# A change to a kernel

A Trainium2 kernel in raw Bass. Each change is traced through the code before it is run; then its result is given, and at the end why.

## The inputs

From the reference program:

~~~python
D_MODEL = 1024
BATCH = 1
SEQ = 512
DEPTH = 1
DEC_BATCH = 8
DEC_SEQ = 8
PAST_LEN = 2048
PAGE_SIZE = 128
N_HEADS_A = 8
HEAD_DIM_A = 64
ROT_DIM = HEAD_DIM_A // 4
ROPE_THETA = 500000.0
N_HEADS_IDX = 4
IDX_DIM = 64
IDX_W_SCALE = (N_HEADS_IDX * IDX_DIM) ** -0.5
TOPK_MAX = 256
Q_BLOCK = 128
N_HEADS_B = 4
KEY_DIM_B = 128
VAL_DIM_B = 128
CHUNK_B = 16
WIDTH_A = N_HEADS_A * HEAD_DIM_A
WIDTH_B = N_HEADS_B * VAL_DIM_B
KEYW_B = N_HEADS_B * KEY_DIM_B
D_FF = ((8 * D_MODEL // 3 + 127) // 128) * 128
EPS = 1e-6
IN_SIZES = (WIDTH_A, WIDTH_A, WIDTH_A, N_HEADS_IDX * IDX_DIM, IDX_DIM, N_HEADS_IDX, KEYW_B, KEYW_B, WIDTH_B, WIDTH_B, D_MODEL, D_MODEL)
IN_OFFSETS = tuple(int(o) for o in np.cumsum(IN_SIZES)[:-1])
N_IN = int(sum(IN_SIZES))
kernel_name = 'dsa_hgrn2_gated_macaron_step'
~~~

The reference program's inputs, by name, type and shape:

~~~text
x_prompt: float32 [1, 512, 1024]
x_sample: float32 [8, 8, 1024]
cache_k: float32 [1, 160, 128, 8, 64]
cache_v: float32 [1, 160, 128, 8, 64]
cache_idx_k: float32 [1, 160, 128, 64]
state_hgrn: float32 [1, 8, 4, 128, 128]
page_table: int32 [8, 16]
ffn1_norm: float32 [1, 1024]
ffn1_w_gate: float32 [1, 1024, 2816]
ffn1_w_up: float32 [1, 1024, 2816]
ffn1_w_down: float32 [1, 2816, 1024]
mix_norm: float32 [1, 1024]
w_in: float32 [1, 1024, 5956]
q_norm: float32 [1, 64]
k_norm: float32 [1, 64]
hgrn_lb: float32 [2, 512]
hgrn_o_norm: float32 [1, 128]
w_proj_attn: float32 [1, 512, 1024]
w_proj_hgrn: float32 [1, 512, 1024]
w_out: float32 [1, 1024, 1024]
ffn2_norm: float32 [1, 1024]
ffn2_w_gate: float32 [1, 1024, 2816]
ffn2_w_up: float32 [1, 1024, 2816]
ffn2_w_down: float32 [1, 2816, 1024]
~~~

## The kernel

This version passes the check below. Parts that the changes do not touch are left out, as marked.

~~~python
from contextlib import ExitStack
import numpy as np
import concourse.bass as bass
from concourse import mybir
F32 = mybir.dt.float32
F32R = mybir.dt.float32r
BF16 = mybir.dt.bfloat16
I32 = mybir.dt.int32
ALU = mybir.AluOpType
ACT = mybir.ActivationFunctionType
AX_X = mybir.AxisListType.X
P = 128
D = 1024
SEQ = 512
NB, NQ = 8, 8
NS = NB * NQ
T = NS + SEQ
HT = T // 2
PAST, PAGE = 2048, 128
NPG = PAST // PAGE
HA, DH = 8, 64
HI, DI = 4, 64
ROT = DH // 4
HR = ROT // 2
TOPK = 256
TOPK_P = min(TOPK, SEQ // 4)
TOPK_S = min(TOPK, (PAST + NQ) // 4)
HB, KD, VD = 4, 128, 128
# ... lines 29 to 36 left out
NT = 1 + SEQ // P
TILE_AT = [0] + [NS + P * i for i in range(SEQ // P)]
IDX_SCALE = float((HI * DI) ** -0.5)
UNIT = 16 * P
# ... lines 41 to 47 stand in the diff
    units = []
    def ffn(f):
        gate, up, down = f"ffn{f}_w_gate", f"ffn{f}_w_up", f"ffn{f}_w_down"
# ... lines 51 to 63 left out
    for i, (at, n) in enumerate(TOKEN_COLS):
# ... lines 65 to 82 left out
TOKEN_COLS = [(OIQ, 256), (OIK, DI + HI), (OK_, 256), (OK_ + 256, 256), (OQ, 256), (OV, 256),
              (OQ + 256, 256), (OV + 256, 256)]
NTOK = len(TOKEN_COLS)
# ... lines 86 to 92 left out
C_ID, C_ONE = 0, P
C_COS = C_ONE + P
C_SIN = C_COS + NT * HR
C_OWN = C_SIN + NT * HR
# ... lines 97 to 101 left out
C_END = C_ROW + 2
PG16 = NB * NPG // 8
PG4 = NB * NPG // 4
LEVELS = [0, 1, 2, 4, 8, 16, 32, 64]
# ... lines 106 to 118 left out
    for at in (0, NS):
# ... lines 120 to 138 left out
def build(nc, w, out):
    units = weight_units(w)
    U = len(units)
    at_unit = {(kind, i): u for u, (kind, i, _, _) in enumerate(units)}
# ... lines 143 to 145 left out
    with ExitStack() as ctx:
# ... lines 147 to 159 left out
        ps = ctx.enter_context(nc.psum_tensor("ps", [P, 8, 512], F32))
        flat = ps[:, :, :].rearrange("p b n -> p (b n)")
        cst, _ = sb("cst", [P, C_END])
        lmask, _ = sb("lmask", [P, len(LEVELS) * P], I32)
        gains, _ = sb("gains", [P, 3, DC])
        gain_q, _ = sb("gain_q", [P, 2, DH])
        bound, _ = sb("bound", [P, 2, HB])
        gain_o, _ = sb("gain_o", [P, 1])
        lbs, _ = sb("lbs", [P, 2, HB])
        page_row, _ = sb("page_row", [P, PG16], I32)
        kv_row, _ = sb("kv_row", [P, PG4], I32)
        rows_b, _ = sb("rows_b", [P, 4 * P], BF16)
        ident_b, _ = sb("ident_b", [P, P], BF16)
        n_at = place[0]
        n_hi, _ = sb("n_hi", [P, DC, T], F32R)
        n_lo, _ = sb("n_lo", [P, DC, T], F32R)
        raw_at = place[0]
        raw, _ = sb("raw", [P, NRAW, UNIT])
        w_lo, _ = sb("w_lo", [P, NRAW, UNIT], F32R, at=raw_at)
        w_hi, _ = sb("w_hi", [P, NW, UNIT], F32R)
        small, _ = sb("small", [P, 96])
        stat, _ = sb("stat", [P, 24])
        eps_col = small[:, 63:64]
        rms, _ = sb("rms", [P, T])
        rms_tok, _ = sb("rms_tok", [P, 2, NT])
        x_at = place[0]
        xT, _ = sb("xT", [P, DC, T])
        qT, e = sb("qT", [P, 4, T], at=x_at)
        kT, _ = sb("kT", [P, 4, T], at=e)
# ... lines 189 to 196 left out
        yout, _ = sb("yout", [P, NT, D], at=e)
        xin, _ = sb("xin", [P, NT, D], at=free_at)
        stage, e = sb("stage", [P, 2, NT, 256], at=free_at)
# ... lines 200 to 204 left out
        bias_p, e = sb("bias_p", [P, 128 + 256 + 384 + 512], BF16, at=bias_p_at)
# ... lines 206 to 230 left out
        g_head, e = sb("g_head", [P, 3, HT], at=e)
        assert e <= mix_at + 75008
        v_own, e = sb("v_own", [NS, 2, NB, VD], at=bias_at - 4 * (256 + 384 + 512))
# ... lines 234 to 237 left out
        GATES_AT = (6, 0, 2, 4)
# ... lines 239 to 246 left out
        g_ring, _ = sb("g_ring", [P, 2, 2 * T], at=v_at)
        g_last, _ = sb("g_last", [P, 2 * T], at=a_end)
# ... lines 249 to 254 left out
        listed, _ = sb("listed", [P, TOPK_S], at=e)
        prob_p, e = sb("prob_p", [P, 2, SEQ], at=kpT_at)
# ... lines 257 to 272 left out
        gates, e = sb("gates", [P, 8, 2, T], at=e)
# ... lines 274 to 277 left out
        assert e <= free_at + 41472
        ident = cst[:, C_ID:C_ID + P]
# ... lines 280 to 294 stand in the diff
            return g_last[:, :] if n == 7 else g_ring[:, n % 2, :]
# ... lines 296 to 318 left out
        TURNS, TURNS_OF = [], [[] for _ in range(NTOK)]
        for i, (at, n) in enumerate(TOKEN_COLS):
# ... lines 321 to 351 left out
        S = sem
# ... lines 353 to 355 left out
            def link(ins):
                count[0] += 1
                ins.then_inc(chain, 1)
                eng.wait_ge(chain, count[0])
# ... lines 360 to 362 left out
        def cols(t):
            return slice(TILE_AT[t], TILE_AT[t] + rows(t))
# ... lines 365 to 372 left out
        X_IN = (32, 16, 16, 16)
# ... lines 374 to 378 left out
        def _(sp):
            def load_unit(u):
                if u >= NRAW:
                    sp.wait_ge(S("unit_done"), u - NRAW + 1)
                for at, k, n, src in units[u][3]:
                    dst = raw[:, u % NRAW, at:at + k * n].rearrange("p (k n) -> p k n", k=k)
                    sp.dma_start(dst, src).then_inc(S(f"w_landed{u % NRAW}"), 16)
            sp.dma_start(cst[:, 0:C_COS], w["cst"][:, 0:C_COS]).then_inc(S("cst_in"), 16)
            sp.dma_start(xin[0:NS, 0, :], w["x_sample"].rearrange("b q d -> (b q) d")).then_inc(S("quarter_in0"), 16)
            for m in range(4):
                sp.dma_start(xin[:, 1:NT, 256 * m:256 * m + 256], w["x_prompt"][0].rearrange("(t p) d -> p t d", p=P)
                             [:, :, 256 * m:256 * m + 256]).then_inc(S(f"quarter_in{m}"), 16)
# ... lines 391 to 393 left out
            sp.dma_start(cst[:, C_COS:], w["cst"][:, C_COS:]).then_inc(S("small_in"), 16)
# ... lines 395 to 401 left out
            def store_piece(i):
                sp.wait_ge(S("gate_out"), i + 1)
                at = i % 4 * HT
# ... lines 405 to 415 stand in the diff
            pool.memset(eps_col, EPS).then_inc(S("eps_in"), 1)
            done = [0]
            def lows(last):
                while done[0] <= min(last, U - 1):
                    u = done[0]
                    n = units[u][2]
                    pool.wait_ge(S("w_hi_done"), u + 1)
                    for at in range(0, n, 512):
# ... lines 424 to 439 stand in the diff
                pair, n = m // 8, m % 8
# ... lines 441 to 456 left out
            def attention_pages():
                pool.wait_ge(S("o_gated"), HB)
                pool.wait_ge(S("o_sq_used"), HB)
# ... lines 460 to 463 left out
                pool.wait_ge(S("page_rows"), 1)
# ... lines 465 to 484 stand in the diff
                for m in range(K_RING, K_RING + 9):
# ... lines 486 to 488 left out
                for pair in range(1, 4):
# ... lines 490 to 492 left out
                    for n in range(1, 8):
# ... lines 494 to 497 left out
                        if pair == 3 and n == 3:
# ... lines 499 to 511 stand in the diff
                else:
# ... lines 513 to 531 left out
            def feature_scales(g):
                for r in range(3):
                    lows(at_unit["feat", 3 * g + r] + 1)
                    for a in range(2):
# ... lines 536 to 538 left out
                        pool.tensor_tensor(z, z, rms[:, :], ALU.mult).then_inc(S("feat_scaled"), 1)
# ... lines 540 to 543 left out
            def decays(g):
                for L in range(1, len(LEVELS)):
                    for a in range(2):
# ... lines 547 to 550 left out
                            pool.wait_ge(S(f"decayed{a}"), 2 * (7 * g + L - 1))
# ... lines 552 to 559 stand in the diff
            state_load(0)
# ... lines 561 to 570 stand in the diff
        def _(act):
            done = [0]
            def split(last):
                while done[0] <= min(last, U - 1):
                    u = done[0]
                    n = units[u][2]
                    act.wait_ge(S(f"w_landed{u % NRAW}"), landed(u))
                    if u >= NW:
                        act.wait_ge(S("unit_done"), u - NW + 1)
                    act.activation(w_hi[:, u % NW, :n], raw[:, u % NRAW, :n], ACT.Copy).then_inc(S("w_hi_done"), 1)
                    done[0] += 1
            def halved(k, c):
                act.wait_ge(S("x_version"), NORM_BASE[k] + c + 1)
                act.activation(n_hi[:, c, :], xT[:, c, :], ACT.Copy, scale=gains[:, k, c:c + 1]).then_inc(S("n_hi_done"), 1)
# ... lines 585 to 591 left out
            def norm(k):
# ... lines 593 to 595 left out
                act.activation(halves(rms[:, :]), bank_pair(SS_BANK[k]), ACT.Sqrt, scale=1.0 / D,
                               bias=eps_col).then_inc(S("rms_done"), 1)
# ... lines 598 to 630 left out
            def token_major():
# ... lines 632 to 634 left out
                for i in range(2):
                    first, n = i * HI * DI, TOKEN_COLS[i][1]
                    for t in range(NT):
                        ins = act.activation(stage[:, i, t, :n], ps[:, t, first:first + n], ACT.Copy,
                                             scale=rms_tok[:, 1, t:t + 1])
# ... lines 640 to 644 left out
                for i in range(2, NTOK):
# ... lines 646 to 663 left out
                    if i in NORMED:
                        act.wait_ge(S("qk_ss"), NORMED.index(i) + 1)
                        act.activation(small[:, 20:40], small[:, 0:20], ACT.Sqrt, scale=1.0 / DH,
                                       bias=eps_col).then_inc(S("qk_rms"), 1)
# ... lines 668 to 671 left out
            def turn_copies(turns):
                for m in turns:
                    n, dst, _ = TURNS[m]
# ... lines 675 to 679 left out
            def index():
# ... lines 681 to 685 left out
                def prompt(m):
                    width = P * (2 + m // 4)
# ... lines 688 to 718 left out
            def features(g):
# ... lines 720 to 743 left out
                for r in range(3):
# ... lines 745 to 748 left out
                    for a in range(2):
                        act.activation(halves((key, query, out_gate)[r][:, 2 * g + a, :]), bank_pair(4 * ((r + 1) % 2) + 2 * a),
                                       ACT.Copy).then_inc(S("feat_raw"), 1)
                    split(u + 2)
                    shaped(r)
            def gate_out(i):
                n = i // 4
                if i % 4 == 3:
# ... lines 757 to 767 stand in the diff
            def block_out(g, a, L):
# ... lines 769 to 772 left out
                for n in range(P // (2 * b)):
# ... lines 774 to 799 stand in the diff
                    act.activation(k_rows[0:NS, a, 0, :], ps[0:NS, 6 + a, 0:KD], ACT.Copy).then_inc(S("k_rows_done"), 1)
                if g:
# ... lines 802 to 809 stand in the diff
                    act.wait_ge(S("state_done"), 4 * h + 4)
                    act.dma_start(out[5][0, 0, h], state[:, a, 1, :]).then_inc(S(f"state_out{a}"), 16)
                    act.wait_ge(S("o_out"), h + 1)
                    act.activation(query[:, h, :], oT[:, h, :], ACT.Square).then_inc(S("o_sq_done"), 1)
            def output_norm():
                act.wait_ge(S("o_sq_used"), HB)
                act.activation(halves(o_rms[:, :]), bank_pair(0), ACT.Sqrt, scale=1.0 / VD,
                               bias=eps_col).then_inc(S("o_rms_done"), 1)
            def prompt_attention():
                def turned(m):
                    width = P * (1 + m // 4)
                    act.wait_ge(S("pp_turned"), m + 1)
                    if m:
                        act.wait_ge(S("pv_done"), m)
                    act.activation(probT_p[:, :, :, :].rearrange("p e s q -> p e (s q)")[:, :, 0:width],
                                   ps[:, 4:6, 0:width], ACT.Copy).then_inc(S("ppT_done"), 1)
                gate_out(IN_HEADS)
# ... lines 827 to 849 stand in the diff
                            act.wait_ge(S(f"state_s_out{b}"), 32)
# ... lines 851 to 853 left out
            def sample_attention():
                def keys(g):
                    for m in range(4 * g, 4 * g + 4, 2):
# ... lines 857 to 859 left out
                        act.activation(kpT[:, m % KPT, :], ps[:, KP_BANK[m % 2], :], ACT.Copy).then_inc(S("kpT_even"), 1)
                def probabilities(pair):
# ... lines 862 to 864 left out
                    for half in range(2):
                        part = slice(HALF_S * half, HALF_S * half + HALF_S)
                        act.activation(prob[:, part], flat[:, part], ACT.Exp, scale=DH ** -0.5, bias=stat[:, 9:10],
                                       accum_out=stat[:, 10 + half:11 + half]).then_inc(S(f"sp_exp{half}"), 1)
                    act.activation(prob[:, PAST:], ps[:, 6, 0:NS], ACT.Exp, scale=DH ** -0.5, bias=stat[:, 9:10],
                                   accum_out=stat[:, 12:13]).then_inc(S("sp_exp"), 1)
                def turned(pair):
                    for j in (0, 2, 4):
                        act.wait_ge(S("sp_turned"), 5 * pair + j + 1)
# ... lines 874 to 880 stand in the diff
                            ins = act.activation(probT_new[:, :], ps[0:NS, 4, 0:P], ACT.Copy)
# ... lines 882 to 891 left out
            def projections():
# ... lines 893 to 900 stand in the diff
                    split(at_unit["out", g] + 1)
# ... lines 902 to 925 left out
            for m in range(2):
                act.wait_ge(S(f"stored{m}"), 16 * sum(len(stores(v)) for v in range(m, NTOK, 2)))
# ... lines 928 to 935 left out
            for g in range(DC // 2):
                if g == 0:
# ... lines 938 to 946 stand in the diff
            act.dma_start(xT[:, :, :].rearrange("p c t -> p (c t)"), scratch_x).then_inc(S("x_back"), 16)
# ... lines 948 to 953 left out
        def _(dve):
# ... lines 955 to 1069 left out
            def index():
# ... lines 1071 to 1081 left out
                for m in range(12):
                    t, h = 2 + m // 4, m % 4
                    width = P * t
# ... lines 1085 to 1102 left out
                dve.tensor_tensor(score_s[NS:P, HALF_S:], newsc[NS:P, 1, 0:NQ], cst[NS:P, C_NEW:C_NEW + NQ],
# ... lines 1104 to 1107 left out
            searches = [(score_p[:, SCORE_AT[t]:SCORE_AT[t] + P * t], TOPK_P, P) for t in range(2, NT)]
            searches.append((score_s[:, :], TOPK_S, P))
# ... lines 1110 to 1116 stand in the diff
                    if n < k // 8:
                        if taken[0] < 2 * PROMPT_ROUNDS:
# ... lines 1119 to 1131 left out
            def biases():
# ... lines 1133 to 1135 left out
                dve.tensor_scalar(bias_p[:, P:], score_p[:, :], TAKEN, -BIG, ALU.not_equal,
                                  ALU.mult).then_inc(S("prompt_biased"), 1)
# ... lines 1138 to 1155 left out
            def whole_rounds():
                dve.memset(small[:, 82:83], TAKEN)
                link(dve.tensor_scalar(whole[:, :], score_s[:, :], small[:, 81:82], None, ALU.is_lt))
                link(dve.copy_predicated(kept_s[:, :], whole[:, :], small[:, 82:83].to_broadcast([P, HALF_S + NQ])))
            def last_round():
                link(dve.match_replace(kept_s[:, :], small[:, 88:96], kept_s[:, :], TAKEN))
# ... lines 1162 to 1187 left out
            def heads(g):
                def level_out(a, L):
# ... lines 1190 to 1192 left out
                    m, mine, bank = lmask[:, L * P:(L + 1) * P], att[:, a, :, :], ps[:, 4 + a, :]
# ... lines 1194 to 1210 left out
                for L in range(1, len(LEVELS)):
                    for a in range(2):
# ... lines 1213 to 1226 left out
                        if h == 0 and L == 1:
                            take(EARLY)
                        if L - 1 < ACT_LEVEL:
                            level_out(a, L - 1)
                for a in range(2):
                    h = 2 * g + a
                    dve.wait_ge(S(f"level_done{a}"), 8 * g + 8)
                    dve.wait_ge(S(f"decayed{a}"), 14 * (g + 1))
# ... lines 1235 to 1240 stand in the diff
                        dve.wait_ge(S("state_added"), 4 * h + i + 1)
# ... lines 1242 to 1250 left out
                        else:
                            dve.tensor_copy(state[:, a, 0, :], ps[:, 2, 0:VD]).then_inc(S("state_done"), 1)
                for a in range(2):
# ... lines 1254 to 1257 left out
                    dve.wait_ge(S("head_read"), h + 1)
# ... lines 1259 to 1273 left out
            def prompt_attention():
                def scaled(m):
                    width = P * (1 + m // 4)
                    st = 8 * (m % 2)
# ... lines 1278 to 1283 left out
                def collect(m):
                    t, hp = 1 + m // 4, m % 4
                    dve.wait_ge(S("pv_done"), m + 1)
                    dve.tensor_copy(aT[:, hp, cols(t)], ps[:, 6, 0:P]).then_inc(S("pa_out"), 1)
                for m in range(STEPS):
                    width = P * (1 + m // 4)
                    st = 8 * (m % 2)
# ... lines 1291 to 1315 stand in the diff
                    if m == 13:
# ... lines 1317 to 1331 left out
            def sample_attention():
# ... lines 1333 to 1339 left out
                def maxima_of(pair, at, first, banks):
                    dve.wait_ge(S("kp_used"), 8 * pair + 2 * (first + banks))
# ... lines 1342 to 1344 left out
                def maxima(pair):
# ... lines 1346 to 1349 left out
                    dve.tensor_scalar(stat[:, 9:10], stat[:, 8:9], -DH ** -0.5, None, ALU.mult).then_inc(S("sp_max"), 1)
                def inverse(pair):
# ... lines 1352 to 1356 left out
                    link(dve.tensor_reduce(stat[:, 14:15], stat[:, 10:13], AX_X, ALU.add))
                    link(dve.reciprocal(stat[:, 15:16], stat[:, 14:15]))
                def turned(pair):
                    for j in (1, 3):
                        dve.wait_ge(S("sp_turned"), 5 * pair + j + 1)
# ... lines 1362 to 1368 stand in the diff
                    if pair:
                        dve.wait_ge(S("o_rows_turned"), pair)
                    dve.tensor_scalar(o_rows[:, :, :], ps[:, 7, 0:2 * P].rearrange("p (r n) -> p r n", r=2),
                                      stat[:, 15:16], None, ALU.mult).then_inc(S("o_rows_done"), 1)
# ... lines 1373 to 1383 left out
                def a_split(part):
                    dve.wait_ge(S("kp_used"), 32)
                    link(dve.tensor_copy(a_hi[:, :, part], aT[:, :, part]))
                    dve.tensor_tensor(a_lo[:, :, part], aT[:, :, part], a_hi[:, :, part].bitcast(F32),
                                      ALU.subtract).then_inc(S("a_split"), 1)
# ... lines 1389 to 1481 left out
        def _(pe):
# ... lines 1483 to 1659 left out
            def index():
# ... lines 1661 to 1675 left out
                def dots(ph):
                    pe.wait_ge(S("ipT_done"), 4 * ph + 4)
                    if ph:
                        pe.wait_ge(S("rel_done"), 2 * ph)
                    else:
                        pe.wait_ge(S("iq_both"), 16)
                        pe.wait_ge(S("weigh_done"), 1)
                    for i in range(4):
                        for e in range(2):
                            ins = pe.matmul(ps[32 * i:32 * i + 32, 2 + e, :], iq_s[DI * e:DI * e + DI, 4 * (ph % 2) + i, :],
                                            ipT[DI * e:DI * e + DI, (4 * ph + i) % 8, :], start=True, stop=True)
                    ins.then_inc(S("dots_done"), 1)
# ... lines 1688 to 1725 left out
            def features(g):
# ... lines 1727 to 1734 left out
                for r in range(3):
                    u = at_unit["feat", 3 * g + r]
                    hi, lo = unit(u)
                    if r == 0 and g == 0:
                        pe.wait_ge(S("turned_out"), len(TURNS))
                        pe.wait_ge(S("stage_done"), NTOK)
                    if r == 0 and g:
                        pe.wait_ge(S("feat_raw"), 6)
                    if r == 1:
                        pe.wait_ge(S("stage_done"), i + 1)
                    if r == 2:
                        pe.wait_ge(S("feat_raw"), 6 * g + 2)
                    for a in range(2):
                        for k in range(DC):
                            at = k * 256 + a * P
                            for t in range(2):
                                ins = product(ps[:, 4 * ((r + 1) % 2) + 2 * a + t, 0:HT], hi[:, at:at + P], lo[:, at:at + P],
                                              n_hi[:, k, t * HT:(t + 1) * HT], n_lo[:, k, t * HT:(t + 1) * HT],
                                              k == 0, k == DC - 1)
                    ins.then_inc(S("unit_done"), 1)
# ... lines 1755 to 1764 stand in the diff
                                  n_hi[:, k, t * HT:(t + 1) * HT], n_lo[:, k, t * HT:(t + 1) * HT],
                                  k == 0, k == DC - 1)
                if part[-1] == 1:
                    ins.then_inc(S("unit_done" if i % 4 == 3 else "gate_half"), 1)
            def heads(g):
# ... lines 1770 to 1773 left out
                else:
                    pe.wait_ge(S("feat_ready"), 2)
# ... lines 1776 to 1782 stand in the diff
                        if L:
                            pe.wait_ge(S(f"level_in{a}"), 8 * g + L)
                            pe.wait_ge(S(f"level_out{a}"), 8 * g + L)
                        if L == 0:
                            pe.matmul(ps[0:NS, 6 + a, 0:NS], key[:, h, 0:NS], query[:, h, 0:NS], start=True, stop=True)
                            for t in range(1, NT):
                                ins = pe.matmul(ps[:, 4 + a, P * (t - 1):P * t], key[:, h, cols(t)], query[:, h, cols(t)],
                                                start=True, stop=True)
                        else:
                            if LEVELS[L] < NQ:
                                pe.matmul(ps[0:NS, 6 + a, 0:NS // 2], k_lev[:, a, 0:NS], right_half(q_lev[:, a, 0:NS], L),
                                          start=True, stop=True)
                            for t in range(1, NT):
# ... lines 1796 to 1802 stand in the diff
                    for t in range(NT):
                        dst = ps[0:NS, 6 + a, 0:KD] if t == 0 else ps[:, 4 + a, P * (t - 1):P * t]
                        ins = pe.transpose(dst, k_lev[:, a, cols(t)], ident)
                    ins.then_inc(S("k_turned"), 1)
# ... lines 1807 to 1819 stand in the diff
                            pe.wait_ge(S("state_done"), 4 * h + i - 1)
                        pe.matmul(ps[:, 2 + i % 2, 0:VD], k_rows[:, a, i + 1, :], v[i + 1], start=True,
# ... lines 1822 to 1832 stand in the diff
                        ins = pe.matmul(o_s[:, NQ * b:NQ * b + NQ], state_s[:, a, b, :], q_lev[:, a, NQ * b:NQ * b + NQ],
                                        start=False, stop=b == NB - 1)
                    ins.then_inc(S("o_summed"), 1)
                    pe.wait_ge(S("v_own_done"), h + 1)
                    pe.wait_ge(S("k_rows_done"), 2 * g + 2)
                    if a:
                        pe.wait_ge(S("state_done"), 4 * h + 4)
                    for m in range(2):
                        ins = pe.matmul(ps[:, 2 + m if a else 5 + 2 * m, :], k_rows[0:NS, a, 0, :],
                                        v_own[:, a, 4 * m:4 * m + 4, :], start=True, stop=True)
# ... lines 1843 to 1849 stand in the diff
                        ins = pe.matmul(ps[32 * h:32 * h + 32, t, 0:HT], ones[:, 0:32],
                                        query[:, h, t * HT:(t + 1) * HT], start=True, stop=True)
                    ins.then_inc(S("o_sq_used"), 1)
            def o_spread(h):
# ... lines 1854 to 1856 left out
                for t in range(2):
                    ins = pe.matmul(ps[:, 6 + t, 0:HT], ones[32 * h:32 * h + 1, :],
                                    o_rms[32 * h:32 * h + 1, t * HT:(t + 1) * HT], start=True, stop=True)
                ins.then_inc(S("o_spread"), 1)
            def prompt_attention():
# ... lines 1862 to 1875 stand in the diff
                    pe.wait_ge(S("pp_done"), m + 1)
                    if m:
                        pe.wait_ge(S("ppT_done"), m)
                    for e in range(2):
                        for s in range(t):
                            ins = pe.transpose(ps[:, 4 + e, s * P:(s + 1) * P], prob_p[:, e, s * P:(s + 1) * P], ident)
                    ins.then_inc(S("pp_turned"), 1)
                def values(m):
                    t, hp = 1 + m // 4, m % 4
                    pe.wait_ge(S("ppT_done"), m + 1)
                    if m:
                        pe.wait_ge(S("pa_out"), m)
                    for s in range(t):
                        for e in range(2):
                            ins = pe.matmul(ps[64 * e:64 * e + 64, 6, 0:P], v_tok[:, s, DH * (2 * hp + e):DH * (2 * hp + e + 1)],
                                            probT_p[:, e, s, :], start=s == 0, stop=s == t - 1)
                    ins.then_inc(S("pv_done"), 1)
                pe.wait_ge(S("o_out"), HB)
# ... lines 1894 to 1908 stand in the diff
                values(STEPS - 1)
            def sample_attention():
                pe.wait_ge(S("q_blk_done"), 1)
                pe.wait_ge(S("pa_out"), 16)
                pe.wait_ge(S("gate_out"), 4 * HA)
# ... lines 1914 to 1924 left out
                def dots(pair, n):
                    kc, par, g = n // 2, n % 2, 8 * pair + n
                    if n == 0 and pair:
                        pe.wait_ge(S("sp_exp"), pair)
                        pe.wait_ge(S("sp_exp1"), pair)
                    if par == 0:
                        mine = slice(NS * (kc // 2), NS * (kc // 2) + NS)
                        pe.matmul(ps[:, kc, :], rows_b[mine, pair * P:(pair + 1) * P],
                                  bias_s[mine, 512 * (kc % 2):512 * (kc % 2) + 512],
                                  start=True, stop=False, skip_group_check=True)
                    pe.wait_ge(S("kpT_even"), 2 * g + 2)
                    pe.wait_ge(S("kpT_odd"), 2 * g + 2)
                    for hp in range(4):
                        ins = pe.matmul(ps[32 * hp:32 * hp + 32, kc, :], q_blk[:, pair, hp, par, :],
                                        kpT[:, (4 * g + hp) % KPT, :], start=False, stop=par == 1, skip_group_check=True)
                    ins.then_inc(S("kp_used"), 1)
# ... lines 1941 to 2116 left out
~~~

## The check

Each version is built for the chip and then run in the instruction-level simulator with its race detector on. The run must end, and the outputs must be finite and agree with the reference within bounds. A version can fail by a data race, a semaphore race, a deadlock, NaN or inf, wrong values, a read of memory that it has not written, or a refusal by the build. The simulator fills memory that was never written with NaN and refuses most reads of bytes that still belong to an earlier tile.

## Change 1, to the kernel above

~~~diff
--- before.py
+++ after.py
@@ -41,7 +41,7 @@
 N_IDX = HI * DI + DI + HI
 NRAW, NW = 3, 2
 def gate_quarter(n):
-    return (3, 2, 0, 1)[n // 2]
+    return (n // 2 + 3) % 4
 def weight_units(w):
     def cols(name, rows, at, n):
         return w[name][rows[0]:rows[1], at:at + n].rearrange("(k p) n -> p k n", p=P)
@@ -280,15 +280,28 @@
         ones = cst[:, C_ONE:C_ONE + P]
         scratch_g = nc.dram_tensor("scratch_g", (8, P, 2 * T), F32, kind="Internal").ap()
         scratch_x = nc.dram_tensor("scratch_x", (P, DC * T), F32, kind="Internal").ap()
-        IN_HEADS = 16
-        UNITS_IN_HEADS = IN_HEADS // 4
+        IN_HEADS = 2 * HB
         STEPS = 2 * HA
-        def head_bank(i):
-            return i % 4 if i // 4 % 2 == 0 else (1, 6, 1, 0)[i % 4]
+        NARROW = HA
+        def pieces_of_step(m):
+            if m < NARROW:
+                return [IN_HEADS + 2 + 2 * m, IN_HEADS + 3 + 2 * m]
+            i = IN_HEADS + 2 + NARROW + m
+            return [i] if i < PIECES else []
+        def gate_bank(i):
+            if i < IN_HEADS:
+                return i % 4
+            if i == IN_HEADS:
+                return 6
+            return 3 if i % 2 == 0 and i < IN_HEADS + 2 + 2 * NARROW else 7
+        def score_banks(m):
+            if m < NARROW:
+                return ps[:, 2 * (m % 2), :].rearrange("p (e w) -> p e w", e=2)
+            return ps[:, 2 * (m % 2):2 * (m % 2) + 2, :]
         PIECES = 4 * HA
         def g_piece(i):
             n, at = i // 4, i % 4 * HT
-            return g_head[:, i % 3, :] if i < IN_HEADS else g_out(n)[:, at:at + HT]
+            return g_head[:, i % 3, :] if i < 2 * HB else g_out(n)[:, at:at + HT]
         def g_home(n):
             return scratch_g[2 * gate_quarter(n) + n % 2]
         def g_out(n):
@@ -405,11 +418,11 @@
                 sp.dma_start(g_home(i // 4)[:, at:at + HT], g_piece(i)).then_inc(S(f"head_stored{i % 3}"), 16)
             for u in range(NRAW, U):
                 n = u - NRAW - at_unit["gate", 0]
-                if 0 <= n < UNITS_IN_HEADS:
+                if n in (0, 1):
                     for i in range(4 * n, 4 * n + 3):
                         store_piece(i)
                 load_unit(u)
-                if 0 <= n < UNITS_IN_HEADS:
+                if n in (0, 1):
                     store_piece(4 * n + 3)
         @block.gpsimd
         def _(pool):
@@ -424,16 +437,6 @@
                         part = slice(at, min(at + 512, n))
                         ins = pool.tensor_tensor(w_lo[:, u % NRAW, part], raw[:, u % NRAW, part],
                                                  w_hi[:, u % NW, part].bitcast(F32), ALU.subtract)
-                    ins.then_inc(S("w_lo_done"), 1)
-                    done[0] += 1
-            def low_part(m):
-                u = done[0]
-                if m == 0:
-                    pool.wait_ge(S("w_hi_done"), u + 1)
-                part = slice(512 * m, 512 * m + 512)
-                ins = pool.tensor_tensor(w_lo[:, u % NRAW, part], raw[:, u % NRAW, part], w_hi[:, u % NW, part].bitcast(F32),
-                                         ALU.subtract)
-                if m == 3:
                     ins.then_inc(S("w_lo_done"), 1)
                     done[0] += 1
             def key_group(m):
@@ -465,20 +468,20 @@
                 for m in range(K_RING):
                     key_group(m)
                 value_group(6)
-                for n in range(UNITS_IN_HEADS, 8):
+                for n in range(2, 8):
                     lows(min(at_unit["gate", n] + 2, at_unit["proj", 0]))
                     if n == 6:
-                        pool.wait_ge(S("gate_stored1"), 16)
+                        pool.wait_ge(S("gate_stored1"), 32)
                         value_group(5)
                     if n == 7:
-                        pool.wait_ge(S("gate_stored0"), 32)
+                        pool.wait_ge(S("gate_stored0"), 48)
                         value_group(4)
                     part = g_out(n).rearrange("p (a t) -> p a t", a=2)
                     pool.wait_ge(S("gate_out"), 4 * n + 4)
                     for a in range(2):
                         ins = pool.tensor_tensor(part[:, a, :], part[:, a, :], rms[:, :], ALU.mult)
                     ins.then_inc(S("gate_scaled"), 1)
-                    pool.wait_ge(S("gate_scaled"), n - UNITS_IN_HEADS + 1)
+                    pool.wait_ge(S("gate_scaled"), n - 1)
                     pool.dma_start(g_home(n), g_out(n)).then_inc(S(f"gate_stored{n % 2}"), 16)
                 pool.wait_ge(S("unit_done"), at_unit["gate", 7] + 1)
                 value_group(0)
@@ -499,13 +502,13 @@
                             lows(at_unit["proj", 1])
                 for m in range(24 - LEFT + V_RING, 32):
                     value_group(m)
-                for q in (2, 3):
-                    pool.wait_ge(S(f"quarter_in{q}"), X_IN[q] + 16)
-                    for n in range(2):
-                        for a in range(2):
-                            part = gates[:, GATES_AT[q] + n, a, :]
-                            ins = pool.tensor_tensor(part, part, rms[:, :], ALU.mult)
-                    ins.then_inc(S("gate_scaled"), 1)
+                pool.wait_ge(S("quarter_in3"), X_IN[3] + 16)
+                at = GATES_AT[3]
+                for n in range(2):
+                    for a in range(2):
+                        part = gates[:, at + n, a, :]
+                        ins = pool.tensor_tensor(part, part, rms[:, :], ALU.mult)
+                ins.then_inc(S("gate_scaled"), 1)
             def state_load(h):
                 if h < 2:
                     pool.wait_ge(S("index_done"), 1)
@@ -552,8 +555,6 @@
                         pool.tensor_tensor(first, first, end, ALU.mult).then_inc(S(f"decayed{a}"), 1)
                         pool.wait_ge(S(f"decayed{a}"), 2 * (7 * g + L - 1) + 1)
                         pool.tensor_tensor(right, right, mid, ALU.mult).then_inc(S(f"decayed{a}"), 1)
-                    if 3 <= L <= 6:
-                        low_part(L - 3)
                     if g and L == 2:
                         state_load(2)
                         state_load(3)
@@ -561,10 +562,10 @@
             state_load(1)
             for g in range(2):
                 decays(g)
-                lows(at_unit["gate", 2 * g + 2 if g == 0 else 4])
+                lows(at_unit["gate", g + 1])
                 state_store(2 * g)
                 state_store(2 * g + 1)
-            lows(at_unit["gate", 5])
+            lows(at_unit["gate", 3])
             attention_pages()
             lows(U)
         @block.scalar
@@ -757,11 +758,11 @@
                     act.wait_ge(S("unit_done"), at_unit["gate", n] + 1)
                 else:
                     act.wait_ge(S("gate_half"), 3 * n + i % 4 + 1)
-                if 3 <= i < IN_HEADS:
+                if 3 <= i < 2 * HB:
                     act.wait_ge(S(f"head_stored{i % 3}"), 16 * (i // 3))
-                elif n == 6:
-                    act.wait_ge(S("gate_stored0"), 16)
-                bank = head_bank(i) if i < IN_HEADS else 6 if i == IN_HEADS else 7
+                elif 4 <= n < 7:
+                    act.wait_ge(S(f"gate_stored{n % 2}"), 16 * ((n - 2) // 2))
+                bank = gate_bank(i)
                 act.activation(g_piece(i), ps[:, bank, 0:HT], ACT.Copy).then_inc(S("gate_out"), 1)
                 if i % 4 == 3:
                     split(at_unit["gate", n] + 2)
@@ -774,26 +775,13 @@
                     at = 2 * b * n
                     ins = act.activation(att[at:at + b, a, :, at + b:at + 2 * b], scores[at:at + b, :, n, :], ACT.Copy)
                 ins.then_inc(S(f"level_out{a}"), 1)
-            def own_values(h):
-                a, g = h % 2, h // 2
-                if g:
-                    act.wait_ge(S("head_read"), 2 * g)
-                else:
-                    act.wait_ge(S("prompt_biased"), 1)
-                for b in range(NB):
-                    ins = act.activation(v_own[:, a, b, :], stage[0:NS, g, 0, a * VD:(a + 1) * VD], ACT.Copy,
-                                         scale=cst[0:NS, C_OWN + NQ * b:C_OWN + NQ * b + 1])
-                ins.then_inc(S("v_own_done"), 1)
             def heads(g):
-                act.wait_ge(S("stage_done"), NTOK + g + 1)
-                for a in range(2):
-                    own_values(2 * g + a)
-                for i in range(8 * g, 8 * g + 3):
+                for i in range(4 * g, 4 * g + 3):
                     gate_out(i)
                 for L in range(ACT_LEVEL, len(LEVELS)):
                     for a in range(2):
                         block_out(g, a, L)
-                gate_out(8 * g + 3)
+                gate_out(4 * g + 3)
                 for a in range(2):
                     act.wait_ge(S("k_turned"), 2 * g + a + 1)
                     act.activation(k_rows[:, a, 1:NT, :], ps[:, 4 + a, :].rearrange("p (t k) -> p t k", t=4), ACT.Copy)
@@ -802,8 +790,6 @@
                     act.dma_start(v_tok[:, :, :], out[3][0, 0].rearrange("(t p) h d -> p t (h d)", p=P)).then_inc(S("v_back"), 16)
                 for a in range(2):
                     h = 2 * g + a
-                    for i in range(8 * g + 4 + 2 * a, 8 * g + 6 + 2 * a):
-                        gate_out(i)
                     act.wait_ge(S("o_summed"), h + 1)
                     act.activation(oT[:, h, NS:T], ps[:, 4 * a, :], ACT.Copy)
                     act.activation(oT[:, h, 0:NS], ps[:, 1 + 5 * a, 0:NS], ACT.Copy).then_inc(S("o_out"), 1)
@@ -827,23 +813,21 @@
                 for m in range(STEPS):
                     width = P * (1 + m // 4)
                     st = 8 * (m % 2)
-                    if IN_HEADS + 1 + m < PIECES:
-                        if IN_HEADS + 1 + m == 28:
-                            act.wait_ge(S("pp_max"), m + 1)
-                        gate_out(IN_HEADS + 1 + m)
                     act.wait_ge(S("pp_max"), m + 1)
                     if m:
                         act.wait_ge(S("pp_turned"), m)
                     for e in range(2):
-                        ins = act.activation(prob_p[:, e, :width], ps[:, 2 * (m % 2) + e, :width], ACT.Exp, scale=DH ** -0.5,
+                        ins = act.activation(prob_p[:, e, :width], score_banks(m)[:, e, :width], ACT.Exp, scale=DH ** -0.5,
                                              bias=stat[:, st + 2 + e:st + 3 + e], accum_out=stat[:, st + 4 + e:st + 5 + e])
                     ins.then_inc(S("pp_exp"), 1)
+                    for i in pieces_of_step(m - 1) if m else [IN_HEADS + 1]:
+                        gate_out(i)
                     if m:
                         turned(m - 1)
                     if m == STEPS - 1:
                         act.wait_ge(S("pp_dots"), STEPS)
                         act.dma_start(v_new[:, :], out[7][0].rearrange("b q h d -> (b q) (h d)")).then_inc(S("v_new_back"), 16)
-                    if m == 8:
+                    if m == 7:
                         act.wait_ge(S("lists_done"), 1)
                         for b in range(2):
                             act.wait_ge(S(f"state_out{b}"), 32)
@@ -874,7 +858,7 @@
                         if j == 0 and pair:
                             act.wait_ge(S("v_used"), 2 * NPG * pair)
                         if j == 0 and pair == 0:
-                            act.wait_ge(S("gate_stored1"), 32)
+                            act.wait_ge(S("gate_stored1"), 48)
                         if j < 4:
                             ins = act.activation(probT[:, j, :, :], ps[:, 4, :].rearrange("p (s r) -> p s r", s=4), ACT.Copy)
                         else:
@@ -893,8 +877,8 @@
                 for g in range(DC // 2):
                     split(at_unit["proj", g] + 1)
                     act.wait_ge(S(f"quarter_in{g}"), X_IN[g] + 16)
-                    if g >= 2:
-                        act.wait_ge(S("gate_scaled"), 8 - UNITS_IN_HEADS + g - 1)
+                    if g == 3:
+                        act.wait_ge(S("gate_scaled"), 7)
                     part = gates[:, GATES_AT[g]:GATES_AT[g] + 2, :, :]
                     act.activation(part, part, ACT.Sigmoid).then_inc(S("gates_done"), 1)
                 for g in range(DC // 2):
@@ -938,9 +922,9 @@
                     act.wait_ge(S("sp_turned"), 20)
                 else:
                     act.wait_ge(S("v_used"), 4 * (25 + g))
-                if g == 2:
+                if g == 3:
                     for m in range(3):
-                        act.wait_ge(S(f"head_stored{m}"), 16 * len(range(m, IN_HEADS, 3)))
+                        act.wait_ge(S(f"head_stored{m}"), 16 * len(range(m, 2 * HB, 3)))
                 at = GATES_AT[g]
                 act.dma_start(gates[:, at:at + 2, :, :].rearrange("p n a t -> p n (a t)"),
                               scratch_g[2 * g:2 * g + 2].rearrange("n p t -> p n t")).then_inc(S(f"quarter_in{g}"), 16)
@@ -1110,7 +1094,7 @@
             PROMPT_ROUNDS = 3 * TOPK_P // 8
             ROUNDS = PROMPT_ROUNDS + TOPK_S // 8
             taken = [0]
-            EARLY = 6
+            EARLY = 5
             def take_half():
                 n, second = divmod(taken[0], 2)
                 for scores, k, r in searches:
@@ -1235,6 +1219,11 @@
                     dve.tensor_tensor(q_lev[:, a, :], query[:, h, :], decay[:, h, :], ALU.mult)
                     dve.tensor_tensor(k_lev[:, a, :], key[:, h, :], left[:, a, :], ALU.mult).then_inc(S(f"level_in{a}"), 1)
                 for a in range(2):
+                    v0 = stage[0:NS, g, 0, a * VD:(a + 1) * VD]
+                    dve.tensor_tensor(v_own[:, a, :, :], v0.unsqueeze(1).to_broadcast([NS, NB, VD]),
+                                      cst[0:NS, C_OWN:C_OWN + NS:NQ].unsqueeze(2).to_broadcast([NS, NB, VD]),
+                                      ALU.mult).then_inc(S("v_own_done"), 1)
+                for a in range(2):
                     h = 2 * g + a
                     dec = decay[:, h, :]
                     for i in range(4):
@@ -1291,25 +1280,26 @@
                     dve.wait_ge(S("pp_dots"), m + 1)
                     if m >= 2:
                         dve.wait_ge(S("pp_done"), m - 1)
-                    link(dve.tensor_reduce(stat[:, st:st + 2], ps[:, 2 * (m % 2):2 * (m % 2) + 2, :width], AX_X, ALU.max))
+                    link(dve.tensor_reduce(stat[:, st:st + 2], score_banks(m)[:, :, :width], AX_X, ALU.max))
                     dve.tensor_scalar(stat[:, st + 2:st + 4], stat[:, st:st + 2], -DH ** -0.5, None,
                                       ALU.mult).then_inc(S("pp_max"), 1)
                     if m:
                         scaled(m - 1)
                     if m >= 2:
                         collect(m - 2)
-                    for _ in range(3):
+                    for _ in range(4):
                         if taken[0] < 2 * ROUNDS:
                             take_half()
-                    if m == 7:
+                    if m == 5:
+                        assert taken[0] == 2 * ROUNDS
                         dve.engine_nop().then_inc(S("lists_done"), 1)
-                    if m == 9:
+                    if m == 8:
                         chosen_of_halves()
                         boundary()
+                    if m == 9:
+                        whole_rounds()
+                        last_round()
                     if m == 10:
-                        whole_rounds()
-                    if m == 11:
-                        last_round()
                         sample_biases()
                     if m == 12:
                         sample_queries()
@@ -1362,7 +1352,7 @@
                         if j == 1 and pair:
                             dve.wait_ge(S("v_used"), 2 * NPG * pair)
                         if j == 1 and pair == 0:
-                            dve.wait_ge(S("gate_stored1"), 32)
+                            dve.wait_ge(S("gate_stored1"), 48)
                         dve.tensor_copy(probT[:, j, :, :], ps[:, 5, :].rearrange("p (s r) -> p s r", s=4)).then_inc(S("spT_odd"), 1)
                 def rows_out(pair):
                     dve.wait_ge(S("v_used"), 2 * NPG * (pair + 1))
@@ -1755,10 +1745,10 @@
             def gate_piece(i, part):
                 n, a, t = i // 4, i // 2 % 2, i % 2
                 hi, lo = unit(at_unit["gate", n])
-                head = i < IN_HEADS
-                if part[0] == 0 and not head:
-                    pe.wait_ge(S("gate_out"), i if i > IN_HEADS + 1 else i - 1)
-                bank = head_bank(i) if head else 6 if i == IN_HEADS else 7
+                if part[0] == 0 and i >= 4:
+                    one = i >= IN_HEADS + 2 + 2 * NARROW
+                    pe.wait_ge(S("gate_out"), i - 3 if i < IN_HEADS else i if one else i - 1)
+                bank = gate_bank(i)
                 for k in range(DC // 2 * part[0], DC // 2 * part[-1] + DC // 2):
                     at = k * 256 + a * P
                     ins = product(ps[:, bank, 0:HT], hi[:, at:at + P], lo[:, at:at + P],
@@ -1776,7 +1766,6 @@
                     pe.wait_ge(S("feat_done"), 10)
                     pe.wait_ge(S("o_out"), 2)
                     pe.wait_ge(S("state_s_done"), 2)
-                    pe.wait_ge(S("gate_out"), 8)
                 for L in range(len(LEVELS)):
                     for a in range(2):
                         h = 2 * g + a
@@ -1796,7 +1785,7 @@
                                 ins = pe.matmul(ps[:, 4 + a, 64 * (t - 1):64 * t], k_lev[:, a, cols(t)],
                                                 right_half(q_lev[:, a, cols(t)], L), start=True, stop=True)
                         ins.then_inc(S(f"level_done{a}"), 1)
-                    gate_piece(8 * g + L // 2, (L % 2,))
+                    gate_piece(4 * g + L // 2, (L % 2,))
                 for a in range(2):
                     pe.wait_ge(S(f"level_in{a}"), 8 * g + 8)
                     pe.wait_ge(S(f"level_out{a}"), 8 * g + 8)
@@ -1807,13 +1796,8 @@
                 for a in range(2):
                     h = 2 * g + a
                     o_p, o_s = ps[:, 4 * a, :], ps[:, 1 + 5 * a, 0:NS]
-                    if a:
-                        pe.wait_ge(S("o_out"), 2 * g + 1)
-                    else:
-                        pe.wait_ge(S("gate_out"), 8 * g + 4)
-                    tail = 8 * g + 4 + 2 * a
-                    gate_piece(tail, (0,))
-                    pe.wait_ge(S("k_rows_done"), 2 * g + 2)
+                    pe.wait_ge(S("k_rows_done"), h + 1)
+                    pe.wait_ge(S("gate_out"), 4 * g + 4)
                     v = [stage[0:rows(t), g, t, a * VD:(a + 1) * VD] for t in range(NT)]
                     for i in range(4):
                         if 4 * h + i >= 2:
@@ -1822,11 +1806,9 @@
                                   stop=True).then_inc(S("state_added"), 1)
                         pe.matmul(o_p[:, P * i:P * i + P], v[i + 1], att[:, a, i, :], start=True, stop=i == 0)
                         if i:
-                            gate_piece(*((tail, (1,)), (tail + 1, (0,)), (tail + 1, (1,)))[i - 1])
                             pe.wait_ge(S("state_done"), 4 * h + i)
                             pe.matmul(o_p[:, P * i:P * i + P], state[:, a, (i + 1) % 2, :], q_lev[:, a, cols(i + 1)],
                                       start=False, stop=True).then_inc(S("state_used"), 1)
-                    pe.wait_ge(S("gate_out"), tail + 1 - a)
                     pe.wait_ge(S(f"state_in{a}"), 16 * (g + 1))
                     pe.matmul(o_s, v[0], att_s[:, a, :], start=True, stop=False)
                     for b in range(NB):
@@ -1843,7 +1825,6 @@
                     ins.then_inc(S("head_read"), 1)
             def output_norm():
                 pe.wait_ge(S("o_out"), HB - 1)
-                pe.wait_ge(S("gate_out"), IN_HEADS)
                 for h in range(HB):
                     pe.wait_ge(S("o_sq_done"), h + 1)
                     for t in range(2):
@@ -1862,14 +1843,22 @@
                 def dots(m):
                     t, hp = 1 + m // 4, m % 4
                     width, at = P * t, P * t * (t - 1) // 2
+                    banks = score_banks(m)
                     if m >= 2:
                         pe.wait_ge(S("pp_exp"), m - 1)
-                    for e in range(2):
-                        pe.matmul(ps[:, 2 * (m % 2) + e, :width], ident_b[:, :], bias_p[:, at:at + width], start=True, stop=False)
+                    if m == NARROW + 1:
+                        pe.wait_ge(S("gate_out"), IN_HEADS + 1 + 2 * NARROW)
+                    bias = bias_p[:, at:at + width]
+                    if m < NARROW:
+                        pe.matmul(banks[:, :, :width], ident_b[:, :], bias.unsqueeze(1).to_broadcast([P, 2, width]),
+                                  start=True, stop=False)
+                    else:
+                        for e in range(2):
+                            pe.matmul(banks[:, e, :width], ident_b[:, :], bias, start=True, stop=False)
                     for e in range(2):
                         part = slice(64 * e, 64 * e + 64)
-                        ins = pe.matmul(ps[:, 2 * (m % 2) + e, :width], qT[part, hp, cols(t)], kT[part, hp, NS:NS + width],
-                                        start=False, stop=True)
+                        ins = pe.matmul(banks[:, e, :width], qT[part, hp, cols(t)], kT[part, hp, NS:NS + width],
+                                        start=False, stop=m >= NARROW or e == 1)
                     ins.then_inc(S("pp_dots"), 1)
                 def turn(m):
                     t = 1 + m // 4
@@ -1894,15 +1883,15 @@
                 gate_piece(IN_HEADS, (0, 1))
                 pe.wait_ge(S("prompt_biased"), 1)
                 pe.wait_ge(S("o_rms_done"), 1)
+                dots(0)
                 pe.wait_ge(S("state_s_done"), HB)
-                dots(0)
                 gate_piece(IN_HEADS + 1, (0, 1))
                 pe.wait_ge(S("v_back"), 16)
                 for m in range(STEPS):
                     if m + 1 < STEPS:
                         dots(m + 1)
-                    if IN_HEADS + 2 + m < PIECES:
-                        gate_piece(IN_HEADS + 2 + m, (0, 1))
+                    for i in pieces_of_step(m):
+                        gate_piece(i, (0, 1))
                     if m:
                         values(m - 1)
                     turn(m)
~~~

### Trace

1. Hunks in order.
- `gate_quarter`: quarters 3,0,1,2 for n//2 = 0..3 (was 3,2,0,1).
- `IN_HEADS` 16 to 8; new `pieces_of_step`, `gate_bank`, `score_banks`; `g_piece` bounded by `2 * HB`.
- SP: head stores for gate units 0 and 1 only.
- Pool: `low_part` removed; `lows` targets lowered; scaling and storing for n = 2..7; quarter 3 alone scaled late.
- ACT: `own_values` and its waits removed; `gate_out` waits and banks changed; pieces follow the exp; `gate_stored1` 48; the lists are used at m = 7.
- DVE: `v_own` built here; `EARLY` 5; four halves per step; sample steps up to `sample_biases` moved up.
- PE: gate waits, tails removed from `heads`, packed `dots`, `dots(0)` moved up.

2. Do pieces cover 0..31 once each? `heads(g)` issues 4g..4g+3. Then come 8, 9, then 10+2m and 11+2m for m = 0..7 (10..25), then 18+m for m = 8..13 (26..31). ACT takes 9 at step 0 and `pieces_of_step(m - 1)` later, ending with 31 at step 14. The order matches PE, so `gate_half` 3n+i%4+1 and `unit_done` keep their meaning.

3. PSUM reuse by gate pieces. Pieces 0..7 use banks 0..3, and piece i waits `gate_out` i-3, which is piece i-4 evacuated. Piece 8 is in bank 6, 9 in bank 7, 10 in bank 3 with wait 9 (piece 7 out), 11 in bank 7 with wait 10 (piece 9 out), 24 in bank 3 with wait 23 (piece 22 out), 25 in bank 7 with wait 24 (piece 23 out). From 26 on, all are in bank 7 and wait i. Piece 8 leaves bank 6 before `values(0)`, because piece 10 waited 9.

4. Does `dots` collide with bank 3? Steps m < 8 use only bank 0 or 2, in halves of 256 columns; widths are 128 and 256. `dots(9)` takes banks 2 and 3 and waits `gate_out` 8+1+16 = 25, that is, piece 24 read. ACT reaches piece 24 at its step 8 after exp(8), which needs only `dots(8)` and `turn(7)`, both issued earlier on PE. No cycle there.

5. Packed scores: one start matmul writes [P,2,width], 512 columns at most, in one bank. The Trainium skill says a first matmul clears the whole bank's bits; there is only one start per bank here, and the two later matmuls add on disjoint columns. Could the check object to partial columns with one `stop`? The kept `o_s` code starts on the whole slice and accumulates `o_s[:, NQ * b:...]` with stop only on the last, without `skip_group_check`; the new form has that shape.

6. `dots(0)` now precedes the `state_s_done` HB wait. It writes bank 0 alone, whose last reader is `o_rms`, closed by `o_rms_done`. Bank 7 (piece 9), bank 2 (`dots(1)`) and bank 3 (piece 10) come after `pe.wait_ge(S("state_s_done"), HB)`.

7. `heads` waits removed on PE. For a = 0, `k_rows_done` 2g+1 suffices for `k_rows[:, 0]`, and banks 2 and 3 are freed by `gate_out` 4g+4. The writes into banks 5 and 7 still sit after `k_rows_done` 2g+2. For a = 1, h+1 equals 2g+2, covering banks 4 and 6. The lost `o_out` 2g+1 guarded tail pieces that no longer exist. In `output_norm`, banks 0 and 1 held pieces 4 and 5 (`gate_out` 8 already awaited) and h = 2's output (`o_out` 3).

8. `v_own` on DVE. Operands: `v0` stepped 0 over NB, and `cst` columns C_OWN, C_OWN+8, and so on, 8 columns matching the old `NQ * b`; all start at partition 0. Who orders `stage`? PE's `features` waits `stage_done` i+1 (i's definition is not printed) before heads, and DVE has waited `level_done` 8g+8. Reuse at g = 1: `head_read` h+1 was awaited by DVE for h = 0 and 1. `v_own_done` reaches h+1 per head.

9. Lost wait: `prompt_biased` protected what `v_own` overlays. In the old code ACT waited it before every block of heads(0), and DVE's `level_done` 8 depended on those blocks. So the old DVE program had to issue the biases before this point. Does `EARLY` 5 move them later? The call of `biases` is left out. If its position is fixed, DVE program order puts the read first, and DVE's wait for `level_done` 8g+8, which PE raises after DVE's later `level_in`, covers it.

10. Half-rounds: TOPK_P = 128 gives 48 rounds, plus 32, so 160 halves. Steps 0..5 take up to 24, as the old steps 0..7 did. The new `assert taken[0] == 2 * ROUNDS` depends on earlier `take` calls, left out; one fewer early round may or may not have slack.

11. Weight flow. `lows(gate 1)` after `decays(0)` needs less than the old target of gate 2. `lows(gate 2)` needs `split(gate 2)`, called in `gate_out(3)`; `lows(gate 3)` needs `split` in `gate_out(7)`. Pool at n = 2 runs `lows(gate 4)`, whose split follows piece 11, whose low part is ready. SP loads gate 3 at n = 0 and gate 4 at n = 1, after pieces 4..6 are stored. No cycle appears.

12. Store counts: even n = 2,4,6 give `gate_stored0` 16,32,48; odd n = 3,5,7 give `gate_stored1` likewise. `gate_out` for n = 4,5,6 waits 16,16,32, so the `g_ring` slot is free, and a later store cannot start before the wait it could falsify. Pool waits 32 at n = 6 and 48 at n = 7, the old n = 5 and n = 6 stores.

13. Late loads. Quarters 0..2 are stored already scaled; quarter 3 waits `head_stored` totals over 8 pieces. `gate_scaled` is 6, then 7 for quarter 3, which ACT awaits. Scratch homes and weight columns both go by `gate_quarter`, though the column code is not printed.

14. `g_last`: piece 28 is read at ACT step 11 after `pp_max` 12, which the removed special wait also demanded. By then DVE has finished steps 9 and 10. The sample steps up to `sample_biases` move one or two steps earlier; ACT's load at step 7 precedes the use at step 8, but their overlays are left out.

15. Nothing printed fails. The riskiest new access is the DVE `v_own` write over the old score bytes, closed by DVE's `level_done` wait after the biases, given step 9. The next risk is the added assert. The forecast is that the change passes.

Verdict before the run: it passes the check (chance of passing: 75 in 100).

### Result

The version failed with a data race.

~~~text
PsumBankConflict: PSUM bank conflict (core 0): PE WRITE(ps) and the earlier PE WRITE(ps) both use PSUM bank 0, partitions 0-31, and nothing orders them: the earlier instruction is PE instruction #5544 and engine PE is only synchronized with PE instructions through #5518. PSUM collision: two Tensor Engine matmuls from different row tiles (stationary operands at SBUF partitions 0 and 64, tiling mode 64x128) write the same PSUM bank quadrant (partitions 0-127 and 0-127) without ordering. The PE array runs different row tiles of one tiling mode concurrently; on trn2 this is NRT error 1004 (PSUM_COLLISION) at 4 or more fp32 columns per matmul and silently wrong sums at 1-2 columns.
Prior Instruction I-11104 :  PE Matmult out=[dt.float32@ps_set:[[4096, 128], [1, 128]]] in=[dt.float32@kT_71_set+64:[[2304, 64], [1, 128]], dt.float32@qT_70_set+64:[[2304, 64], [1, 128]]] start_tensor_calc=False stop_tensor_calc=False tile_size=(64, 128) tile_position=(0, 0) 
Current Instruction I-11105 :  PE Matmult out=[dt.float32@ps_set+256:[[4096, 128], [1, 128]]] in=[dt.float32@kT_71_set+147520:[[2304, 64], [1, 128]], dt.float32@qT_70_set+147520:[[2304, 64], [1, 128]]] start_tensor_calc=False stop_tensor_calc=True tile_size=(64, 128) tile_position=(64, 0)  update:S[pp_dots]++1
~~~

## Trying a fix

The message names two `dots(0)` products. Prior I-11104 takes `kT_71` and `qT_70` from partition 0 and writes `ps` from column 0. I-11105 takes them from partition 64 (147520 = 64 * 2304 + 64) and writes from column 256. Both 128-column outputs lie in bank 0 on all partitions. Formerly `2 * (m % 2) + e` gave each row tile its own bank; the narrow branch of `score_banks` packs both into one. Disjoint columns and queue order do not separate concurrent row tiles, and PE has observed itself only through #5518, before #5544. The second product must wait for the first's completion in every narrow step. The finished `o_summed`, at HB, can count this without another semaphore; separate banks would take bank 3 back from the gate pieces.

~~~diff
--- before.py
+++ after.py
@@ -1858,6 +1858,10 @@
                     for e in range(2):
                         part = slice(64 * e, 64 * e + 64)
+                        if m < NARROW and e == 1:
+                            pe.wait_ge(S("o_summed"), HB + m + 1)
                         ins = pe.matmul(banks[:, e, :width], qT[part, hp, cols(t)], kT[part, hp, NS:NS + width],
                                         start=False, stop=m >= NARROW or e == 1)
+                        if m < NARROW and e == 0:
+                            ins.then_inc(S("o_summed"), 1)
                     ins.then_inc(S("pp_dots"), 1)
                 def turn(m):
~~~

`o_summed` rises once per head, to HB, and ACT's printed waits ask for no more. PE has awaited `o_out` HB, which ACT raises after those waits, so the added increments disturb none of them. Each narrow step then adds one and waits for HB + m + 1, ordering the row tiles; `pp_dots` keeps its counts. A left-out use of `o_summed`, or a later fault in the reused buffers, remains possible but less likely than passing. Chance of passing: 77 in 100.

The patched version passed the check.

The run confirms that ordering the two row tiles through `o_summed` clears the race, that no left-out use of `o_summed` is disturbed in this check, and that the rest of the change holds; the patched version was not run on a chip. The patch cures the fault. It gives up the overlap of the two row tiles in the eight narrow steps and keeps the packed scores.

## Why change 1 failed

The deciding rule is in the message and in the Trainium skill's PSUM page: different row tiles may not access one bank at the same time, and software must keep them apart.

The fault is a hazard on a chip as well: the PSUM page reports error 1004 at four or more columns. This kernel itself was not run on a chip.

The trace in hindsight. Step 5 went wrong. It closed the packed scores with "the two later matmuls add on disjoint columns", having checked only the written bits and the start and stop flags. It never asked which rows of the array each matmul uses.

The likeness it drew to `o_s` misses this point: `state_s[:, a, b, :]` and `q_lev[:, a, ...]` take all partitions, so those matmuls share one row tile.

The printed code showed the difference. `qT[part, hp, cols(t)]` with `64 * e` gives row positions 0 and 64. The index `dots` does the same with `DI * e` and gives each its own bank, `2 + e`.

Step 4 noted that the scores lie "in halves of 256 columns" of one bank, and looked only for collisions with gate pieces. Step 15's "Nothing printed fails" was therefore false, and it ranked the wrong access as riskiest. The `v_own` write and the added assert, which it feared, both held when the patched version passed.

To carry over. When a change packs the outputs of several matmuls into one PSUM bank, check the start partition of each matmul's operands: different row tiles of one tiling mode writing the same bank and quadrant need an order beyond queue order, even on disjoint columns.
